# A change to a kernel

A Trainium2 kernel in raw Bass. Each change is traced through the code before it is run; then its result is given, and at the end why.

## The inputs

From the reference program:

~~~python
D_MODEL = 1024
BATCH = 1
SEQ = 256
DEPTH = 1
DEC_BATCH = 8
DEC_SEQ = 4
PAST_LEN = 2048
PAGE_SIZE = 128
D_MIX = D_MODEL
GLA_WIDTH = D_MIX // 2
GLA_HEADS = 4
GLA_DV = GLA_WIDTH // GLA_HEADS
GLA_KDIM = GLA_WIDTH // 2
GLA_DK = GLA_KDIM // GLA_HEADS
GLA_LOWRANK = 16
GLA_NORMALIZER = 16.0
HGRN_WIDTH = D_MIX - GLA_WIDTH
HGRN_EXPAND = 128
HGRN_HEADS = HGRN_WIDTH // HGRN_EXPAND
HGRN_DK = HGRN_EXPAND
HGRN_FDIM = HGRN_HEADS * HGRN_DK
HGRN_DV = HGRN_WIDTH // HGRN_HEADS
D_IN = 2 * GLA_KDIM + 2 * GLA_WIDTH + GLA_LOWRANK + 2 * HGRN_FDIM + 2 * HGRN_WIDTH
CHUNK = 64
N_EXPERTS = 32
TOP_K = 4
D_FF = D_MODEL
SWIGLU_LIMIT = 7.0
SWIGLU_ALPHA = 1.702
MOE_BLOCK = 128
PLE_DIM = 256
EPS = 1e-6
kernel_name = 'hymba_gla_hgrn2_moe_ple_step'
_drawn_inputs = setup_inputs
def setup_inputs(seed: int = 0) -> dict:
    key = jax.random.key(seed)
    ks = jax.random.split(key, 25)
    f32 = jnp.float32
    def nrm(k, shape, scale):
        return jax.random.normal(k, shape, f32) * scale
    return {
        'x_prompt': nrm(ks[0], (BATCH, SEQ, D_MODEL), 1.0),
        'x_sample': nrm(ks[1], (DEC_BATCH, DEC_SEQ, D_MODEL), 1.0),
        'p_prompt': nrm(ks[2], (DEPTH, BATCH, SEQ, PLE_DIM), 1.0),
        'p_sample': nrm(ks[3], (DEPTH, DEC_BATCH, DEC_SEQ, PLE_DIM), 1.0),
        'state_gla': nrm(ks[4], (DEPTH, DEC_BATCH, GLA_HEADS, GLA_DK, GLA_DV), 0.5),
        'state_hgrn': nrm(ks[5], (DEPTH, DEC_BATCH, HGRN_HEADS, HGRN_DK, HGRN_DV), 0.5),
        'g_mix': 1.0 + nrm(ks[6], (DEPTH, D_MODEL), 0.1),
        'w_in': nrm(ks[7], (DEPTH, D_MODEL, D_IN), D_MODEL ** -0.5),
        'w_gk2': nrm(ks[8], (DEPTH, GLA_LOWRANK, GLA_KDIM), GLA_LOWRANK ** -0.5),
        'b_gk2': nrm(ks[9], (DEPTH, GLA_KDIM), 0.1),
        'gn_gla': 1.0 + nrm(ks[10], (DEPTH, GLA_DV), 0.1),
        'lb_logits': nrm(ks[11], (DEPTH + 1, HGRN_FDIM), 0.1),
        'gn_hgrn': 1.0 + nrm(ks[12], (DEPTH, HGRN_DV), 0.1),
        'w_out': nrm(ks[13], (DEPTH, D_MIX, D_MODEL), D_MIX ** -0.5),
        'g_ffn': 1.0 + nrm(ks[14], (DEPTH, D_MODEL), 0.1),
        'w_router': nrm(ks[15], (DEPTH, D_MODEL, N_EXPERTS), D_MODEL ** -0.5),
        'b_router': nrm(ks[16], (DEPTH, N_EXPERTS), 0.01),
        'w_gu': nrm(ks[17], (DEPTH, N_EXPERTS, D_MODEL, 2 * D_FF), D_MODEL ** -0.5),
        'b_gu': nrm(ks[18], (DEPTH, N_EXPERTS, 2 * D_FF), 0.02),
        'w_dn': nrm(ks[19], (DEPTH, N_EXPERTS, D_FF, D_MODEL), D_FF ** -0.5),
        'b_dn': nrm(ks[20], (DEPTH, N_EXPERTS, D_MODEL), 0.02),
        'g_ple': 1.0 + nrm(ks[21], (DEPTH, D_MODEL), 0.1),
        'w_ple_gate': nrm(ks[22], (DEPTH, D_MODEL, D_MODEL), D_MODEL ** -0.5),
        'w_ple_proj': nrm(ks[23], (DEPTH, PLE_DIM, D_MODEL), PLE_DIM ** -0.5),
        'g_final': 1.0 + nrm(ks[24], (D_MODEL,), 0.1),
    }
def setup_inputs(seed=0):
    import zlib
    import numpy as np
    out = dict(_drawn_inputs(seed))
    spreads = {}
    factors = {'b_gu': 6.013, 'b_dn': 6.925, 'g_ple': 3.56}
    for name, (base, spread) in spreads.items():
        noise = np.random.default_rng([zlib.crc32(name.encode()), seed]).standard_normal(out[name].shape)
        drawn = base * np.exp(spread * noise) if base else spread * noise
        out[name] = __import__('jax').numpy.asarray(drawn.astype(out[name].dtype))
    for name, factor in factors.items():
        out[name] = (out[name] * factor).astype(out[name].dtype)
    return out
~~~

## The kernel

This version passes the check below. Parts that the changes do not touch are left out, as marked.

~~~python
from contextlib import ExitStack
import concourse.bass as bass
from concourse import mybir
F32 = mybir.dt.float32
I32 = mybir.dt.int32
U32 = mybir.dt.uint32
ALU = mybir.AluOpType
ACT = mybir.ActivationFunctionType
AX_X = mybir.AxisListType.X
P = 128
BANK = 512
EPS = 1e-6
SLOTS = 64
SWIGLU_LIMIT = 7.0
SWIGLU_ALPHA = 1.702
GLA_NORMALIZER = 16.0
CHUNK = 64
class Links:
    def __init__(self, eng, sem, base=0):
        self.eng, self.sem, self.base, self.n = eng, sem, base, 0
    def add(self, ins):
        self.n += 1
        ins.then_inc(self.sem, 1)
    def wait(self):
        self.eng.wait_ge(self.sem, self.base + self.n)
def build(nc, io, out):
    D = io["x_prompt"].shape[2]
    L = io["x_prompt"].shape[1]
    SB, SL = io["x_sample"].shape[:2]
    S = SB * SL
    T = L + S
    E = io["w_router"].shape[2]
    FF = io["w_dn"].shape[2]
    PLE = io["w_ple_proj"].shape[1]
    GH, GK, GV = io["state_gla"].shape[2:]
    HH, HK, HV = io["state_hgrn"].shape[2:]
    RANK = io["w_gk2"].shape[1]
    KD = D // P
    KF = FF // P
    TT = L // P
    NT = TT + 1
    NCH = L // CHUNK
    PAIRS = GH * GK // P
    HEADS = GH + HH
    KU = PAIRS + HH
    TOPK = 4
    BLOCKS = -(-T // SLOTS)
# ... lines 48 to 50 left out
    G = 4
# ... lines 52 to 60 left out
    NG = len(group_cols)
    Z_Q1, Z_K1, Z_Q2, Z_F2, Z_V, Z_I2, Z_G1, Z_G2 = 0, 2, 4, 8, 12, 16, 20, 24
    NZ = NG * G
    WSLOTS = 4
    UNITS = KD + KF // 2
    UCOLS = 2 * FF
    assert 2 * FF == 2 * D
    with ExitStack() as ctx:
        def sb(name, shape, dt=F32):
            return ctx.enter_context(nc.sbuf_tensor(name, shape, dt))
        def sem(name):
            return ctx.enter_context(nc.semaphore(name))
        ring = sb("ring", [P, UNITS * UCOLS])
        at = [0]
        def carve(*dims):
            n = 1
            for d in dims:
                n *= d
            v = ring[:, at[0]:at[0] + n]
            at[0] += n
            if len(dims) == 1:
                return v
            names = "abcd"[:len(dims)]
            return v.rearrange("p (" + " ".join(names) + ") -> p " + " ".join(names),
                               **{k: d for k, d in zip(names, dims)})
# ... lines 86 to 114 left out
        gbuf, ubuf, sbuf, hidT, xrow, yrow = (blk[:, i * bc:(i + 1) * bc] for i in range(6))
# ... lines 116 to 119 left out
        aT = sb("aT", [P, KD, T])
        acc = sb("acc", [P, KD, T])
        s0 = sb("s0", [P, 2, SB, P])
        QUAD = 4
        assert E % QUAD == 0 and KD * QUAD * SLOTS <= min(KD * T, 2 * SB * P)
        xsT = [v[:, 0:KD * QUAD * SLOTS].rearrange("p (c x s) -> p c x s", c=KD, x=QUAD)
               for v in (aT[:].rearrange("p c t -> p (c t)"), s0[:].rearrange("p i b v -> p (i b v)"))]
# ... lines 127 to 132 left out
        smp = sb("smp", [P, 2, P])
        smask = sb("smask", [P, SB])
        squares = tok[:].rearrange("p t d -> p (t d)")[:, 0:KD * T].rearrange("p (c t) -> p c t", t=T)
        pgt = blk[:, 0:2 * T].rearrange("p (i t) -> p i t", t=T)
        fin = blk[:, 2 * T:(2 + KD) * T].rearrange("p (c t) -> p c t", t=T)
        vmask = sb("vmask", [P, 2, SB, P])
        after_v = vmask[:, 1].rearrange("e b v -> e (b v)")
        lgs = after_v[0:E, 0:T]
        gateT = after_v[:, T:2 * T]
        rcol = sb("rcol", [P, NT])
        rinv = sb("rinv", [P, T])
        lnbuf = sb("lnbuf", [P, T])
        ident = sb("ident", [P, P])
        ones = sb("ones", [P, P])
        upper = sb("upper", [P, P])
        reset = sb("reset", [P, T])
        maskf = ring[:, BLOCKS * SLOTS:BLOCKS * SLOTS + P + 32]
        maski = sb("maski", [P, P + 32], I32)
        b_dn = vmask[:, 0].rearrange("e b v -> e (b v)")
        seqmask = sb("seqmask", [32, SB])
        iota_i = ring[:, 0:BLOCKS * SLOTS].bitcast(I32)
        iota1 = sb("iota1", [P, BLOCKS * SLOTS])
        eps = sb("eps", [P, 1])
        NV = 4 * KD + PAIRS + 2 * HH + 2
        vec_rows = sb("vec_rows", [NV, P])
        vecT = sb("vecT", [P, NV])
        V_MIX, V_FFN, V_PLE, V_FIN, V_BGK = 0, KD, 2 * KD, 3 * KD, 4 * KD
        V_LB = V_BGK + PAIRS
        V_GN = V_LB + 2 * HH
        lbt = sb("lbt", [P, 6, HH])
        r1w = sb("r1w", [P, KD, RANK])
        r1T = sb("r1T", [RANK, T])
        gk2 = sb("gk2", [RANK, GH * GK])
        dec = sb("dec", [P, KU, NCH + SB])
        w_rt = sb("w_rt", [P, KD, E])
        b_rt = sb("b_rt", [P, E])
        bgu = sb("bgu", [P, 2 * FF])
        ehot = sb("ehot", [P, SLOTS])
        pT = sb("pT", [P, PLE // P, T])
        w_pp = sb("w_pp", [P, PLE // P, D])
        logit = sb("logit", [P, NT, E])
        top8 = sb("top8", [P, NT, 8])
        idx8 = sb("idx8", [P, NT, 8], U32)
        idxf = sb("idxf", [P, NT, TOPK])
# ... lines 177 to 189 left out
        ps = ctx.enter_context(nc.psum_tensor("ps", [P, 8, BANK], F32))
# ... lines 191 to 204 left out
        bgu_loaded = sem("bgu_loaded")
        bdn_loaded = sem("bdn_loaded")
        gateT_done = sem("gateT_done")
        gateT_copied = sem("gateT_copied")
# ... lines 209 to 258 left out
        h_done = sem("h_done")
# ... lines 260 to 263 left out
        pp_done = sem("pp_done")
        pp_copied = sem("pp_copied")
# ... lines 266 to 273 left out
        pk_ready = sem("pk_ready")
        gate_done = sem("gate_done")
        pk_exp = sem("pk_exp")
        memb_ready = sem("memb_ready")
        rank_done = sem("rank_done")
        cnt_ready = sem("cnt_ready")
        u_loaded = [sem(f"u_loaded{i}") for i in range(UNITS)]
        u_used = sem("u_used")
        sel_ready = sem("sel_ready")
        selg_ready = sem("selg_ready")
        ehot_ready = sem("ehot_ready")
        tok_zeroed = sem("tok_zeroed")
        rows_zeroed = sem("rows_zeroed")
# ... lines 287 to 323 left out
        LOOP_G = 5
        LATE = LOOP_G * G
        LATE_HEADS = (0, 2, 3, 5)
        SQ_LAST = 1 + KD + KD // 2
        SUM_BANK = (7, 0, 5, 5)
        CB_BANK = (6, 7, 4, 5)
        LAST_BANK = (0, 6, 2, 4)
        XG_BANK = (2, 3, 6, 7)
        PAIRS_E = E // 2
        CB_ALL = (PAIRS_E - 1) * (KD // 2)
        U_ALL = E * UNITS
        def unit_src(e, c):
            if c < KD:
                return io["w_gu"][0, e, c * P:(c + 1) * P, :]
            c = 2 * (c - KD)
            return io["w_dn"][0, e, c * P:(c + 2) * P, :].rearrange("(c p) n -> p c n", p=P)
        def unit_dst(c):
            v = ring[:, c * UCOLS:(c + 1) * UCOLS]
            return v if c < KD else v.rearrange("p (c n) -> p c n", c=2)
        def most_rows(eng):
            eng.wait_ge(cnt_ready, 1)
            return eng.value_load(cnt_i[0:1, E:E + 1], min_val=0, max_val=T)
        def overflow_blocks(eng, most, body, after=None):
            n = eng.alloc_register(f"blocks_{eng.engine.name}")
            eng.reg_mov(n, 0)
            with eng.If(most > SLOTS):
                with eng.Fori(0, E) as e:
                    c = eng.value_load(cnt_i[0:1, bass.ds(e, 1)], min_val=0, max_val=T)
                    with eng.Fori(1, BLOCKS) as j:
                        with eng.If(c > j * SLOTS):
                            body(eng.snap(n, min_val=0, max_val=E * BLOCKS), e, j)
                            eng.reg_add(n, n, 1)
                if after:
                    after(eng.snap(n, min_val=1, max_val=E * BLOCKS))
        @block.sync
        def _(sp):
            cols = [(io["w_in"], c0 + j * P) for c0 in group_cols for j in range(G)]
            cols += [(io["w_out"], j * P) for j in range(KD)]
            def load_cols(i):
                w, c0 = cols[i]
                if i >= WSLOTS:
                    last = i - WSLOTS
                    if last < NZ:
                        sp.wait_ge(z_done, last + 1)
                    else:
                        sp.wait_ge(h_done, last - NZ + 1)
                sp.dma_start(wst[:, i % WSLOTS], w[0, :, c0:c0 + P].rearrange("(c p) n -> p c n", p=P)) \
                    .then_inc(w_loaded[i % WSLOTS], 16)
            def state_dram(gla, hgrn, u):
                if u < PAIRS:
                    return gla[0][:, 2 * u:2 * u + 2].rearrange("b h k v -> (h k) b v")
                return hgrn[0][:, u - PAIRS].rearrange("b k v -> k b v")
            def load_state(u):
                sp.dma_start(states[u], state_dram(io["state_gla"], io["state_hgrn"], u)).then_inc(state_loaded[u], 16)
            for i in range(LATE + G):
                load_cols(i)
                if i == NZ // 2:
                    for u in range(2):
                        load_state(u)
            sp.wait_ge(att_done, HEADS)
            for u in range(2, KU):
                load_state(u)
            for i in range(LATE + G, NZ):
# ... lines 387 to 393 left out
                    load_cols(NZ + LATE_HEADS.index(h))
                if h >= GH or h % 2 == 1:
                    u = h // 2 if h < GH else h - GH + PAIRS
                    sp.wait_ge(su_used, h + 1)
                    sp.dma_start(state_dram(out[4], out[5], u), states[u]).then_inc(s0_stored, 16)
            sp.wait_ge(su_done, HEADS)
            sp.dma_start(b_dn[0:E, :], io["b_dn"][0]).then_inc(bdn_loaded, 16)
            sp.wait_ge(o_ready, HEADS)
            sp.wait_ge(sp_stored, 16 * 2)
            sp.wait_ge(s0_stored, 16 * KU)
            for c in range(UNITS):
                if c < KD - WSLOTS:
                    load_cols(NZ + WSLOTS + c)
                sp.dma_start(unit_dst(c), unit_src(0, c)).then_inc(u_loaded[c], 16)
            for e in range(1, E):
                for c in range(UNITS):
                    sp.wait_ge(u_used, (e - 1) * UNITS + c + 1)
                    sp.dma_start(unit_dst(c), unit_src(e, c)).then_inc(u_loaded[c], 16)
            most = most_rows(sp)
            def load_block(n, e, j):
                sp.wait_ge(u_used, U_ALL)
                sp.wait_ge(ov_sel, n * 2 + 1)
                for c in range(UNITS):
                    sp.dma_start(unit_dst(c), unit_src(e, c)).then_inc(u_loaded[c], 16)
            def reload_last(n):
                sp.wait_ge(ov_added, n * KD)
                sp.dma_start(unit_dst(UNITS - 1), unit_src(E - 1, UNITS - 1)).then_inc(u_loaded[UNITS - 1], 16)
            overflow_blocks(sp, most, load_block, reload_last)
            for c in range(KD // 2):
                sp.wait_ge(u_used, U_ALL - UNITS + c + 1)
                sp.dma_start(ring[:, c * UCOLS:(c + 1) * UCOLS].rearrange("p (c n) -> p c n", c=2),
                             io["w_ple_gate"][0, 2 * c * P:(2 * c + 2) * P, :].rearrange("(c p) n -> p c n", p=P)) \
                    .then_inc(pg_loaded, 16)
            for t in range(TT):
                sp.wait_ge(out_copied[t], 1)
                sp.dma_start(out[0][0, t * P:(t + 1) * P, :], tok[:, t, :]).then_inc(out_stored, 16)
            sp.wait_ge(out_copied[TT], 2)
# ... lines 431 to 433 left out
        def _(pool):
# ... lines 435 to 444 left out
            pool.affine_select(out=ident[:], in_=ident[:], compare_op=ALU.not_equal, fill=1.0, base=0,
                               pattern=[[-1, P]], channel_multiplier=1).then_inc(consts_ready, 1)
            pool.dma_start(bgu[0:E, :], io["b_gu"][0]).then_inc(bgu_loaded, 16)
            pool.affine_select(out=upper[:], in_=ones[:], compare_op=ALU.is_gt, fill=0.0, base=0,
                               pattern=[[1, P]], channel_multiplier=-1).then_inc(consts_ready, 1)
# ... lines 450 to 474 left out
            pool.memset(rankp[:], 0.0).then_inc(rows_zeroed, 1)
            pool.memset(vmask[:], 0.0).then_inc(rows_zeroed, 1)
            pool.wait_ge(rows_zeroed, 2)
            pool.wait_ge(qk_ready, 1)
# ... lines 479 to 492 left out
        def _(act):
# ... lines 494 to 513 left out
            def inv_rms(k):
                act.wait_ge(ss_ready, k + 1)
                to, src = (slice(0, E), slice(E, 2 * E)) if k == 1 else (slice(0, P), slice(0, P))
                lk.add(act.activation(lnbuf[to], ps[src, SUM_BANK[k], 0:T], ACT.Ln, bias=eps[src, 0:1], scale=1.0 / D))
                lk.wait()
                act.activation(rinv[to], lnbuf[to], ACT.Exp, scale=-0.5).then_inc(rinv_ready, 1)
# ... lines 520 to 532 left out
            def copy_groups(g0, g1):
                with act.Fori(g0, g1) as g:
                    for j in range(G):
                        act.wait_ge(z_done, g * G + (j + 1))
                        act.copy(z[:, bass.ds(g * G + j, 1), :], ps[:, j:j + 1, 0:T]).then_inc(z_copied, 1)
# ... lines 538 to 553 left out
            act.wait_ge(z_copied, LATE)
            act.activation(acc[:, 0:G, :], z[:, Z_I2:Z_I2 + G, :], ACT.Sigmoid).then_inc(sig_ready, 1)
            def copy_late(i, bank):
                act.wait_ge(z_done, LATE + i + 1)
                act.copy(z[:, LATE + i, :], ps[:, bank, 0:T]).then_inc(z_copied, 1)
            for i in range(G):
                copy_late(i, (6, 7, 0, 1)[i])
            act.wait_ge(z_copied, LATE + G)
            act.wait_ge(v_ready, 1)
            act.activation(acc[:, 0:G, :], z[:, Z_G1:Z_G1 + G, :], ACT.Sigmoid).then_inc(sig_ready, 1)
            def heads_rinv(i):
                act.wait_ge(oss_ready, 4 * (i + 1))
                a = osq[:, 4 * i:4 * (i + 1), :]
                lk.add(act.activation(a, ps[:, 0:4, 0:T], ACT.Ln, bias=eps[:, 0:1], scale=1.0 / P))
                lk.wait()
                act.activation(a, a, ACT.Exp, scale=-0.5).then_inc(orinv_ready, 1)
            for h in range(HEADS):
                act.wait_ge(o_done, h + 1)
                act.copy(o_raw[:, h, :], ps[:, 4, 0:T]).then_inc(o_copied, 1)
                act.activation(osq[:, h, :], ps[:, 4, 0:T], ACT.Square).then_inc(osq_ready, 1)
                if h in LATE_HEADS:
# ... lines 575 to 585 left out
            act.wait_ge(rc_done, 1)
            act.copy(rcol[:, 0:TT], ps[:, 1, 0:TT * P:P]).then_inc(rc_copied, 1)
            act.copy(rcol[0:S, TT:NT], ps[0:S, 1, TT * P:TT * P + 1]).then_inc(rc_copied, 1)
            act.wait_ge(rc_copied, 2)
            for t, (t0, n) in enumerate(tiles):
                act.wait_ge(xn_done, t + 1)
                act.activation(tok[0:n, t, :], ps[0:n, 2 + 2 * t:4 + 2 * t, :].rearrange("p b n -> p (b n)"), ACT.Copy,
                               scale=rcol[0:n, t:t + 1]).then_inc(xn_copied, 1)
            act.wait_ge(pk_ready, 1)
            act.activation(pk[:], pk[:], ACT.Exp).then_inc(pk_exp, 1)
            act.wait_ge(gateT_done, 1)
            act.copy(gateT[0:E, :], ps[0:E, 0, 0:T]).then_inc(gateT_copied, 1)
            def copy_gathered(g, j):
                act.wait_ge(xg_done, QUAD * g + j + 1)
                bank = XG_BANK[j] if g == 0 else 2
                act.copy(xsT[g % 2][:, 2 * j:2 * j + 2].rearrange("p c x s -> p (c x s)"), ps[:, bank, :]).then_inc(xs_copied, 1)
            def copy_rows(e):
                act.wait_ge(u_used, (e + 1) * UNITS)
                to = y2[e // 2 % 2][(e % 2) * SLOTS:(e % 2 + 1) * SLOTS]
                for half in range(2):
                    act.copy(to[:, half * BANK:(half + 1) * BANK], ps[half * SLOTS:(half + 1) * SLOTS, 5, :]).then_inc(yr_copied, 1)
            for j in range(QUAD):
                copy_gathered(0, j)
            for e in range(E):
# ... lines 610 to 613 left out
                act.wait_ge(hT_done, e + 1)
                act.copy(hidT, ps[:, 3, :]).then_inc(hT_copied, 1)
                if e + QUAD < E:
                    copy_gathered(e // QUAD + 1, e % QUAD)
                if e % 2 == 1:
                    act.wait_ge(st_done, e // 2 + 1)
                    act.copy(selT[:], ps[:, 3, 0:T]).then_inc(st_copied, 1)
                if e < KD:
                    act.wait_ge(pp_done, e + 1)
                    act.copy(acc[:, e, :], ps[:, 4, 0:T]).then_inc(pp_copied, 1)
            copy_rows(E - 1)
            most = most_rows(act)
            def extra_block(n, e, j):
                act.wait_ge(ov_xs_done, n + 1)
                act.copy(xrow, ps[:, 2, :]).then_inc(ov_xs_copied, 1)
                act.wait_ge(ov_xT_done, n + 1)
                act.copy(xsel, ps[:, 3, :]).then_inc(ov_xT_copied, 1)
                act.wait_ge(ov_gate, n + 1)
                act.activation(sbuf, gbuf, ACT.Sigmoid, scale=SWIGLU_ALPHA).then_inc(ov_sig, 1)
                act.wait_ge(ov_hT_done, n + 1)
                act.copy(hidT, ps[:, 4, :]).then_inc(ov_hT_copied, 1)
                act.wait_ge(ov_st_done, n + 1)
                act.copy(selT1, ps[:, 4, 0:T]).then_inc(ov_st_copied, 1)
                act.wait_ge(ov_y_done, n + 1)
                act.copy(yrow, ps[:, 5, :]).then_inc(ov_y_copied, 1)
                act.wait_ge(ov_added, n * KD + KD)
            overflow_blocks(act, most, extra_block)
# ... lines 641 to 653 left out
            act.wait_ge(rc_done, 2)
            act.copy(rcol[:, 0:TT], ps[:, 1, 0:TT * P:P]).then_inc(rc_copied, 1)
            act.copy(rcol[0:S, TT:NT], ps[0:S, 1, TT * P:TT * P + 1]).then_inc(rc_copied, 1)
            act.wait_ge(rc_copied, 4)
            act.activation(tok[:, 0, :], ps[:, 6:8, :].rearrange("p b n -> p (b n)"), ACT.Copy, scale=rcol[:, 0:1]) \
                .then_inc(out_copied[0], 1)
            act.activation(tok[0:S, TT, 0:BANK], ps[0:S, 4, :], ACT.Copy, scale=rcol[0:S, TT:NT]).then_inc(out_copied[TT], 1)
        @block.tensor
        def _(pe):
            def mm(o, lhsT, rhs, start, stop):
                return pe.matmul(o, lhsT, rhs, start=start, stop=stop, skip_group_check=True)
            pe.wait_ge(consts_ready, 2)
# ... lines 666 to 673 left out
            def project_chunk(j, a):
                for c in range(KD):
                    if a is acc and j == 0:
                        pe.wait_ge(xg0_ready, c + 1)
                    ins = mm(ps[:, j, 0:T], wst[:, j, c, :], a[:, c, :], c == 0, c == KD - 1)
                ins.then_inc(z_done, 1)
# ... lines 680 to 712 left out
            def project_late(i, bank):
                pe.wait_ge(w_loaded[i % G], 16 * (LOOP_G + i // G + 1))
                for c in range(KD):
                    ins = mm(ps[:, bank, 0:T], wst[:, i % G, c, :], aT[:, c, :], c == 0, c == KD - 1)
                ins.then_inc(z_done, 1)
# ... lines 718 to 760 left out
            def unit(h):
                return h // 2 if h < GH else h - GH + PAIRS
            def q_decayed(h):
                return qb_pad[:, unit(h), h % 2, :] if h < GH else e_b[:, unit(h), :]
# ... lines 765 to 774 left out
            def head_sums(h):
                pe.wait_ge(osq_ready, h + 1)
                if h == 0:
                    pe.wait_ge(smp_ready, 2)
                if h == 4:
                    pe.wait_ge(orinv_ready, 1)
                mm(ps[:, h % 4, 0:T], ones[:], osq[:, h, :], True, True).then_inc(oss_ready, 1)
# ... lines 782 to 810 left out
            def stream_chunk(c):
                pe.wait_ge(sq_ready, 1 + c + 1)
                pe.wait_ge(xg_ready, c + 1)
                ins = mm(ps[E:2 * E, SUM_BANK[1], 0:T], ones[:, 0:E], squares[:, c, :], c == 0, c == KD - 1)
                if c == KD - 1:
                    ins.then_inc(ss_ready, 1)
                ins = mm(ps[0:E, 1, 0:T], w_rt[:, c, :], aT[:, c, :], c == 0, c == KD - 1)
                if c == KD - 1:
                    ins.then_inc(lg_done, 1)
            def project_out(c, h0, h1):
                for h in range(h0, h1):
                    ins = mm(ps[:, 4 + c % 4, 0:T], wst[:, (NZ + c) % WSLOTS, h, :], acc[:, h, :], h == 0, h == HEADS - 1)
                return ins
# ... lines 824 to 851 left out
            def rinv_columns(bank):
                for t, (t0, n) in enumerate(tiles):
                    ins = pe.transpose(ps[0:n, bank, t * P:t * P + E], rinv[0:E, t0:t0 + n], ident[0:E, 0:E])
                ins.then_inc(rc_done, 1)
# ... lines 856 to 869 left out
            ins.then_inc(gateT_done, 1)
            pe.wait_ge(gateT_copied, 1)
            pe.wait_ge(xn_copied, NT)
            pe.wait_ge(bdn_loaded, 16)
            pe.wait_ge(bgu_loaded, 16)
            pe.wait_ge(tok_zeroed, 2)
            pe.wait_ge(rows_zeroed, 2)
            def halves(bank, lhsT, rhs0, rhs1, start, stop):
                mm(ps[0:SLOTS, bank, :], lhsT, rhs0, start, stop)
                return mm(ps[SLOTS:P, bank, :], lhsT, rhs1, start, stop)
            def gather_chunk(g, c):
                j = c // 2
                if c % 2 == 0:
                    if g:
                        pe.wait_ge(xs_copied, QUAD * g + j)
                    if j == 0:
                        pe.wait_ge(sel_ready, g + 1)
# ... lines 887 to 893 left out
            def combine(p, c, bank):
                ins = mm(ps[:, bank, 0:T], y2[p % 2][:, c * P:(c + 1) * P], selT[:], True, p > 0)
                if p == 0:
                    ins = mm(ps[:, bank, 0:T], b_dn[:, c * P:(c + 1) * P], gateT, False, True)
                return ins
            def combine_half(p, half):
                pe.wait_ge(yr_copied, 4 * p + 4)
                pe.wait_ge(st_copied, p + 1)
                if 4 * p + 2 * half:
                    pe.wait_ge(rows_added, 4 * p + 2 * half)
                if half:
                    pe.wait_ge(yr_copied, 4 * p + 6)
                for i in (2, 3, 0, 1):
                    ins = combine(p, 4 * half + i, CB_BANK[i])
                    if i % 2:
                        ins.then_inc(cb_done, 1)
            def bias(e):
                pe.wait_ge(ehot_ready, e + 1)
                for b in range(2):
                    halves(b, ehot[:], bgu[:, b * FF:b * FF + BANK], bgu[:, b * FF + BANK:(b + 1) * FF], True, False)
            def gate_up(e, c):
                pe.wait_ge(u_loaded[c], 16 * e + 16)
                if e % QUAD == 0 and c % 2 == 0:
                    pe.wait_ge(xs_copied, e + c // 2 + 1)
                for b in range(2):
                    w0 = c * UCOLS + b * FF
                    ins = halves(b, xsT[e // QUAD % 2][:, c, e % QUAD, :], ring[:, w0:w0 + BANK], ring[:, w0 + BANK:w0 + FF],
                                 False, c == KD - 1)
                ins.then_inc(u_used, 1)
            for c in range(4):
                gather_chunk(0, c)
            for e in range(E):
                g, j = e // QUAD, e % QUAD
# ... lines 927 to 944 left out
                pe.wait_ge(hT_copied, e + 1)
                if e:
                    pe.wait_ge(yr_copied, 2 * e)
                if e >= 2:
                    pe.wait_ge(rows_added, 2 * (e - 2) + 1)
                for c in range(KF // 2):
                    pe.wait_ge(u_loaded[KD + c], 16 * e + 16)
                    for k in range(2):
                        kc = 2 * c + k
                        x0 = (kc % (KF // 2)) * P + (kc // (KF // 2)) * SLOTS
                        w0 = (KD + c) * UCOLS + k * D
                        ins = halves(5, hidT[:, x0:x0 + SLOTS], ring[:, w0:w0 + BANK], ring[:, w0 + BANK:w0 + D],
                                     kc == 0, kc == KF - 1)
                    ins.then_inc(u_used, 1)
                    if c == 1 and e % 2 == 1:
                        pe.wait_ge(selg_ready, g + 1)
                        for t, (t0, m) in enumerate(tiles):
                            ins = pe.transpose(ps[:, 3, t0:t0 + m], selg[0:m, t, j - 1:j + 1, :].rearrange("p a s -> p (a s)"),
                                               ident[0:m, 0:m])
                        ins.then_inc(st_done, 1)
                    if c == 2 and e < KD:
                        if e:
                            pe.wait_ge(pp_copied, e)
                        for k in range(PLE // P):
                            ins = mm(ps[:, 4, 0:T], w_pp[:, k, e * P:(e + 1) * P], pT[:, k, :], k == 0, k == PLE // P - 1)
                        ins.then_inc(pp_done, 1)
                if e < KD:
                    pe.wait_ge(pp_copied, e + 1)
            most = most_rows(pe)
            def extra_block(n, e, j):
                pe.wait_ge(yr_copied, 2 * E)
                pe.wait_ge(st_copied, PAIRS_E)
                pe.wait_ge(rows_added, CB_ALL)
                pe.wait_ge(ov_sel, n * 2 + 1)
                for t, (t0, m) in enumerate(tiles):
                    ins = halves(2, sel[0:m, t, 0, :], tok[0:m, t, 0:D // 2], tok[0:m, t, D // 2:D], t == 0, t == NT - 1)
                ins.then_inc(ov_xs_done, 1)
                for b in range(2):
                    halves(b, ehot[:], bgu[:, b * FF:b * FF + BANK], bgu[:, b * FF + BANK:(b + 1) * FF], True, False)
                pe.wait_ge(ov_xs_copied, n + 1)
                for c in range(KD // 2):
                    ins = pe.transpose(ps[:, 3, c * P:(c + 1) * P], xrow[:, c * P:(c + 1) * P], ident[:])
                ins.then_inc(ov_xT_done, 1)
                pe.wait_ge(ov_xT_copied, n + 1)
                for c in range(KD):
                    x0 = (c % (KD // 2)) * P + (c // (KD // 2)) * SLOTS
                    pe.wait_ge(u_loaded[c], n * 16 + (16 * E + 16))
                    for b in range(2):
                        w0 = c * UCOLS + b * FF
                        ins = halves(b, xsel[:, x0:x0 + SLOTS], ring[:, w0:w0 + BANK], ring[:, w0 + BANK:w0 + FF], False, c == KD - 1)
                ins.then_inc(ov_gu_done, 1)
                pe.wait_ge(ov_hid, n + 1)
                for c in range(KF // 2):
                    ins = pe.transpose(ps[:, 4, c * P:(c + 1) * P], ubuf[:, c * P:(c + 1) * P], ident[:])
                ins.then_inc(ov_hT_done, 1)
                pe.wait_ge(ov_hT_copied, n + 1)
                pe.wait_ge(ov_sel, n * 2 + 2)
                for t, (t0, m) in enumerate(tiles):
                    ins = pe.transpose(ps[:, 4, t0:t0 + m], selg[0:m, t, 0:2, :].rearrange("p a s -> p (a s)"), ident[0:m, 0:m])
                ins.then_inc(ov_st_done, 1)
                for c in range(KF // 2):
                    pe.wait_ge(u_loaded[KD + c], n * 16 + (16 * E + 16))
                    for k in range(2):
                        kc = 2 * c + k
                        x0 = (kc % (KF // 2)) * P + (kc // (KF // 2)) * SLOTS
                        w0 = (KD + c) * UCOLS + k * D
                        ins = halves(5, hidT[:, x0:x0 + SLOTS], ring[:, w0:w0 + BANK], ring[:, w0 + BANK:w0 + D],
                                     kc == 0, kc == KF - 1)
                ins.then_inc(ov_y_done, 1)
                pe.wait_ge(ov_st_copied, n + 1)
                pe.wait_ge(ov_y_copied, n + 1)
                for c in range(KD):
                    if c:
                        pe.wait_ge(ov_added, n * KD + c)
                    r = slice((c // (KD // 2)) * SLOTS, (c // (KD // 2) + 1) * SLOTS)
                    x0 = (c % (KD // 2)) * P
                    mm(ps[:, 6, 0:T], yrow[r, x0:x0 + P], selT1[r, :], True, True).then_inc(ov_cb_done, 1)
                pe.wait_ge(ov_added, n * KD + KD)
            overflow_blocks(pe, most, extra_block)
# ... lines 1024 to 1030 left out
            def final_chunk(c):
                if c == 0:
                    pe.wait_ge(rinv_ready, 3)
                pe.wait_ge(sq_ready, SQ_LAST + c + 1)
                ins = mm(ps[:, SUM_BANK[3], 0:T], ones[:], squares[:, c, :], c == 0, c == KD - 1)
                if c == KD - 1:
                    ins.then_inc(ss_ready, 1)
                pe.wait_ge(fin_ready, c + 1)
                for t, (t0, n) in enumerate(tiles):
                    if t < TT or c < KD // 2:
                        b = (6, 2, 4)[t] + c // 4
                        pe.transpose(ps[0:n, b, (c % 4) * P:(c % 4 + 1) * P], fin[:, c, t0:t0 + n], ident[:])
            pe.wait_ge(pg_loaded, 16 * (KD // 2))
            pe.wait_ge(rows_added, CB_ALL + 1)
            for c in range(KD):
                if c >= 2:
                    pe.wait_ge(pg_scaled, c - 1)
                for i in range(KD):
                    k = i
                    if c == 0:
                        pe.wait_ge(xg_ready, KD + i + 1)
                    ins = mm(ps[:, c % 2, 0:T], ring[:, k * D + c * P:k * D + (c + 1) * P], aT[:, k, :], i == 0, i == KD - 1)
                ins.then_inc(pg_done, 1)
                if c == 0:
                    pe.wait_ge(sq_ready, SQ_LAST)
                    for k in range(KD):
                        ins = mm(ps[:, SUM_BANK[2], 0:T], ones[:], squares[:, k, :], k == 0, k == KD - 1)
                    ins.then_inc(ss_ready, 1)
# ... lines 1059 to 1068 left out
        def _(dve):
# ... lines 1070 to 1076 left out
            for c in range(KD):
                if c % 2 == 0:
                    dve.wait_ge(xT_copied_a, c // 2 + 1)
                else:
                    dve.wait_ge(xT_copied_v, c // 2 + 1)
                dve.tensor_scalar(acc[:, c, :], hT[:, c, :], vecT[:, V_MIX + c:V_MIX + c + 1], None, ALU.mult).then_inc(xg0_ready, 1)
            l0, l1 = vecT[:, V_LB:V_LB + HH], vecT[:, V_LB + HH:V_LB + 2 * HH]
            lk.add(dve.tensor_tensor(lbt[:, 0], l0, l1, ALU.max))
# ... lines 1085 to 1089 left out
            for c in range(KD):
                dve.tensor_tensor(aT[:, c, :], acc[:, c, :], rinv[:], ALU.mult).then_inc(norm_ready, 1)
            for j in range(G):
                dve.wait_ge(z_done, j + 1)
# ... lines 1094 to 1126 left out
            def by_chunk(a):
                return ((a[:, :, 0:L].rearrange("p u (n c) -> p u n c", c=CHUNK), NCH, CHUNK),
                        (a[:, :, L:T].rearrange("p u (n c) -> p u n c", c=SL), SB, SL))
# ... lines 1130 to 1209 left out
            def sample_state(h):
                u = h // 2 if h < GH else h - GH + PAIRS
                st = states[u]
                if h >= GH or h % 2 == 0:
                    lk.add(dve.tensor_tensor(st, st, dec[:, u, NCH:NCH + SB].unsqueeze(2).to_broadcast([P, SB, P]), ALU.mult))
                    lk.wait()
                r = slice((h % 2) * GK, (h % 2 + 1) * GK) if h < GH else slice(0, P)
                dve.wait_ge(su_done, h + 1)
                src = ps[r, 6:8, :].rearrange("p b (s v) -> p (b s) v", v=P)
                dve.tensor_tensor(st[r], st[r], src, ALU.add).then_inc(su_used, 1)
            def head_norm(h):
                dve.wait_ge(orinv_ready, h // 4 + 1)
                gn = vecT[:, V_GN + (h >= GH):V_GN + (h >= GH) + 1]
                lk.add(dve.scalar_tensor_tensor(o_raw[:, h, :], o_raw[:, h, :], gn, osq[:, h, :], ALU.mult, ALU.mult))
                lk.wait()
                dve.tensor_tensor(acc[:, h, :], o_raw[:, h, :], z[:, Z_G1 + h, :], ALU.mult).then_inc(o_ready, 1)
# ... lines 1226 to 1287 left out
            def select(g):
                dve.tensor_tensor(sel[:], iota1[:, 0:SLOTS].unsqueeze(1).unsqueeze(1).to_broadcast([P, NT, QUAD, SLOTS]),
                                  rankp[:, :, g * QUAD:(g + 1) * QUAD].unsqueeze(3).to_broadcast([P, NT, QUAD, SLOTS]),
                                  ALU.is_equal).then_inc(sel_ready, 1)
            def hot(e):
                dve.tensor_copy(ehot[:], ident[:, e:e + 1].to_broadcast([P, SLOTS])).then_inc(ehot_ready, 1)
            def add_half(p, half):
                k = 4 * p + 2 * half
                if k:
                    dve.wait_ge(rows_added, k)
                dve.wait_ge(cb_done, k + 1)
                a = hT[:, 4 * half + 2:4 * half + 4, :]
                dve.tensor_tensor(a, a, ps[:, CB_BANK[2]:CB_BANK[2] + 2, 0:T], ALU.add).then_inc(rows_added, 1)
                dve.wait_ge(cb_done, k + 2)
                a = hT[:, 4 * half:4 * half + 2, :]
                dve.tensor_tensor(a, a, ps[:, CB_BANK[0]:CB_BANK[0] + 2, 0:T], ALU.add).then_inc(rows_added, 1)
# ... lines 1304 to 1334 left out
            def extra_block(n, e, j):
                dve.wait_ge(selg_ready, E // QUAD)
                dve.wait_ge(hid_ready, E)
                dve.wait_ge(rows_added, CB_ALL)
                dve.wait_ge(st_done, PAIRS_E)
                slot = iota1[:, bass.ds(j * SLOTS, SLOTS)]
                dve.tensor_tensor(sel[:, :, 0, :], slot.unsqueeze(1).to_broadcast([P, NT, SLOTS]),
                                  rankp[:, :, bass.ds(e, 1)].to_broadcast([P, NT, SLOTS]), ALU.is_equal).then_inc(ov_chain, 1)
                dve.wait_ge(ov_chain, n * 4 + 1)
                dve.tensor_copy(ehot[:], ident[:, bass.ds(e, 1)].to_broadcast([P, SLOTS])).then_inc(ov_sel, 1)
                for a, b, m in ((0, TT, P), (TT, NT, S)):
                    ins = dve.tensor_tensor(selg[0:m, a:b, 0:2, :], sel[0:m, a:b, 0, :].unsqueeze(2).to_broadcast([m, b - a, 2, SLOTS]),
                                            gate_e[0:m, a:b, bass.ds(e, 1)].unsqueeze(2).to_broadcast([m, b - a, 2, SLOTS]),
                                            ALU.mult)
                ins.then_inc(ov_sel, 1)
                dve.wait_ge(ov_gu_done, n + 1)
                dve.tensor_scalar(gbuf, ps[:, 0, :], SWIGLU_LIMIT, None, ALU.min).then_inc(ov_gate, 1)
                dve.tensor_scalar(ubuf, ps[:, 1, :], -SWIGLU_LIMIT, SWIGLU_LIMIT, ALU.max, ALU.min).then_inc(ov_chain, 1)
                dve.wait_ge(ov_chain, n * 4 + 2)
                dve.scalar_tensor_tensor(ubuf, ubuf, 1.0, gbuf, ALU.add, ALU.mult).then_inc(ov_chain, 1)
                dve.wait_ge(ov_chain, n * 4 + 3)
                dve.wait_ge(ov_sig, n + 1)
                dve.tensor_tensor(ubuf, ubuf, sbuf, ALU.mult).then_inc(ov_hid, 1)
                for c in range(KD):
                    dve.wait_ge(ov_cb_done, n * KD + (c + 1))
                    dve.tensor_tensor(hT[:, c, :], hT[:, c, :], ps[:, 6, 0:T], ALU.add).then_inc(ov_added, 1)
                dve.wait_ge(ov_added, n * KD + KD)
                dve.wait_ge(ov_sel, n * 2 + 2)
                dve.nop().then_inc(ov_chain, 1)
                dve.wait_ge(ov_chain, n * 4 + 4)
# ... lines 1365 to 1374 left out
            def finish(c):
                dve.wait_ge(pg_sig, c + 1)
                lk.add(dve.tensor_tensor(pgt[:, c % 2], pgt[:, c % 2], acc[:, c, :], ALU.mult))
                lk.wait()
                dve.tensor_tensor(hT[:, c, :], hT[:, c, :], pgt[:, c % 2], ALU.add).then_inc(h3_ready, 1)
                dve.wait_ge(h3_ready, c + 1)
                dve.tensor_scalar(fin[:, c, :], hT[:, c, :], vecT[:, V_FIN + c:V_FIN + c + 1], None, ALU.mult) \
                    .then_inc(fin_ready, 1)
# ... lines 1383 to 1393 left out
_INS = ["x_prompt", "x_sample", "p_prompt", "p_sample", "state_gla", "state_hgrn", "g_mix", "w_in", "w_gk2", "b_gk2",
        "gn_gla", "lb_logits", "gn_hgrn", "w_out", "g_ffn", "w_router", "b_router", "w_gu", "b_gu", "w_dn", "b_dn",
        "g_ple", "w_ple_gate", "w_ple_proj", "g_final"]
def kernel(**inputs):
# ... lines 1398 to 1401 left out
    arrays, io = {}, {}
    for name in _INS:
        a = np.ascontiguousarray(inputs[name])
        arrays[f"in_{name}"] = a
        io[name] = nc.dram_tensor(f"in_{name}", a.shape, mybir.dt.from_np(a.dtype), kind="ExternalInput").ap()
# ... lines 1407 to 1409 left out
    out = [nc.dram_tensor(f"out_{i}", tuple(s), F32, kind="ExternalOutput").ap() for i, s in enumerate(shapes)]
# ... lines 1411 to 1414 left out
~~~

## The check

Each version is built for the chip and then run in the instruction-level simulator with its race detector on. The run must end, and the outputs must be finite and agree with the reference within bounds. A version can fail by a data race, a semaphore race, a deadlock, NaN or inf, wrong values, a read of memory that it has not written, or a refusal by the build. The simulator fills memory that was never written with NaN and refuses most reads of bytes that still belong to an earlier tile.

## Change 1, to the kernel above

~~~diff
--- before.py
+++ after.py
@@ -136,19 +136,16 @@
         pgt = blk[:, 0:2 * T].rearrange("p (i t) -> p i t", t=T)
         fin = blk[:, 2 * T:(2 + KD) * T].rearrange("p (c t) -> p c t", t=T)
         vmask = sb("vmask", [P, 2, SB, P])
-        after_v = vmask[:, 1].rearrange("e b v -> e (b v)")
-        lgs = after_v[0:E, 0:T]
-        gateT = after_v[:, T:2 * T]
         rcol = sb("rcol", [P, NT])
         rinv = sb("rinv", [P, T])
         lnbuf = sb("lnbuf", [P, T])
+        lgs = lnbuf[0:E, :]
         ident = sb("ident", [P, P])
         ones = sb("ones", [P, P])
         upper = sb("upper", [P, P])
         reset = sb("reset", [P, T])
         maskf = ring[:, BLOCKS * SLOTS:BLOCKS * SLOTS + P + 32]
         maski = sb("maski", [P, P + 32], I32)
-        b_dn = vmask[:, 0].rearrange("e b v -> e (b v)")
         seqmask = sb("seqmask", [32, SB])
         iota_i = ring[:, 0:BLOCKS * SLOTS].bitcast(I32)
         iota1 = sb("iota1", [P, BLOCKS * SLOTS])
@@ -167,6 +164,8 @@
         w_rt = sb("w_rt", [P, KD, E])
         b_rt = sb("b_rt", [P, E])
         bgu = sb("bgu", [P, 2 * FF])
+        b_dn = bgu[E:2 * E, 0:D]
+        gateT = bgu[E:2 * E, D:D + T]
         ehot = sb("ehot", [P, SLOTS])
         pT = sb("pT", [P, PLE // P, T])
         w_pp = sb("w_pp", [P, PLE // P, D])
@@ -337,9 +336,29 @@
                 return io["w_gu"][0, e, c * P:(c + 1) * P, :]
             c = 2 * (c - KD)
             return io["w_dn"][0, e, c * P:(c + 2) * P, :].rearrange("(c p) n -> p c n", p=P)
+        slots = [ring[:, c * UCOLS:(c + 1) * UCOLS] for c in range(UNITS)]
+        slots.append(vmask[:].rearrange("p i b v -> p (i b v)"))
+        slots.append(acc[:].rearrange("p c t -> p (c t)")[:, 0:UCOLS])
+        V_SLOT, A_SLOT = UNITS, UNITS + 1
+        PP0 = E - KD
+        slot_of, before = [], []
+        queue = [(i, None) for i in range(UNITS + 2)]
+        for u in range(U_ALL):
+            i, prev = queue.pop(0)
+            if i == A_SLOT and u >= (PP0 - 2) * UNITS:
+                i, prev = queue.pop(0)
+            slot_of.append(i)
+            before.append(prev)
+            queue.append((i, u))
+        last_use = {i: u for u, i in enumerate(slot_of)}
+        assert last_use[A_SLOT] < PP0 * UNITS
+        pg_slots = sorted((i for i in range(UNITS)), key=lambda i: last_use[i])[0:KD // 2]
+        def weights(e, c):
+            return slots[slot_of[e * UNITS + c]]
+        def as_unit(v, c):
+            return v if c < KD else v.rearrange("p (c n) -> p c n", c=2)
         def unit_dst(c):
-            v = ring[:, c * UCOLS:(c + 1) * UCOLS]
-            return v if c < KD else v.rearrange("p (c n) -> p c n", c=2)
+            return as_unit(slots[c], c)
         def most_rows(eng):
             eng.wait_ge(cnt_ready, 1)
             return eng.value_load(cnt_i[0:1, E:E + 1], min_val=0, max_val=T)
@@ -377,6 +396,9 @@
                 sp.dma_start(states[u], state_dram(io["state_gla"], io["state_hgrn"], u)).then_inc(state_loaded[u], 16)
             for i in range(LATE + G):
                 load_cols(i)
+                if i == G:
+                    sp.wait_ge(bgu_loaded, 16)
+                    sp.dma_start(b_dn, io["b_dn"][0]).then_inc(bdn_loaded, 16)
                 if i == NZ // 2:
                     for u in range(2):
                         load_state(u)
@@ -397,7 +419,6 @@
                     sp.wait_ge(su_used, h + 1)
                     sp.dma_start(state_dram(out[4], out[5], u), states[u]).then_inc(s0_stored, 16)
             sp.wait_ge(su_done, HEADS)
-            sp.dma_start(b_dn[0:E, :], io["b_dn"][0]).then_inc(bdn_loaded, 16)
             sp.wait_ge(o_ready, HEADS)
             sp.wait_ge(sp_stored, 16 * 2)
             sp.wait_ge(s0_stored, 16 * KU)
@@ -405,10 +426,13 @@
                 if c < KD - WSLOTS:
                     load_cols(NZ + WSLOTS + c)
                 sp.dma_start(unit_dst(c), unit_src(0, c)).then_inc(u_loaded[c], 16)
-            for e in range(1, E):
-                for c in range(UNITS):
-                    sp.wait_ge(u_used, (e - 1) * UNITS + c + 1)
-                    sp.dma_start(unit_dst(c), unit_src(e, c)).then_inc(u_loaded[c], 16)
+            for u in range(UNITS, U_ALL):
+                e, c = u // UNITS, u % UNITS
+                if u == A_SLOT:
+                    sp.wait_ge(h_done, KD)
+                if before[u] is not None:
+                    sp.wait_ge(u_used, before[u] + 1)
+                sp.dma_start(as_unit(weights(e, c), c), unit_src(e, c)).then_inc(u_loaded[c], 16)
             most = most_rows(sp)
             def load_block(n, e, j):
                 sp.wait_ge(u_used, U_ALL)
@@ -420,8 +444,8 @@
                 sp.dma_start(unit_dst(UNITS - 1), unit_src(E - 1, UNITS - 1)).then_inc(u_loaded[UNITS - 1], 16)
             overflow_blocks(sp, most, load_block, reload_last)
             for c in range(KD // 2):
-                sp.wait_ge(u_used, U_ALL - UNITS + c + 1)
-                sp.dma_start(ring[:, c * UCOLS:(c + 1) * UCOLS].rearrange("p (c n) -> p c n", c=2),
+                sp.wait_ge(u_used, last_use[pg_slots[c]] + 1)
+                sp.dma_start(slots[pg_slots[c]].rearrange("p (c n) -> p c n", c=2),
                              io["w_ple_gate"][0, 2 * c * P:(2 * c + 2) * P, :].rearrange("(c p) n -> p c n", p=P)) \
                     .then_inc(pg_loaded, 16)
             for t in range(TT):
@@ -594,7 +618,7 @@
             act.wait_ge(pk_ready, 1)
             act.activation(pk[:], pk[:], ACT.Exp).then_inc(pk_exp, 1)
             act.wait_ge(gateT_done, 1)
-            act.copy(gateT[0:E, :], ps[0:E, 0, 0:T]).then_inc(gateT_copied, 1)
+            act.copy(gateT, ps[0:E, 0, 0:T]).then_inc(gateT_copied, 1)
             def copy_gathered(g, j):
                 act.wait_ge(xg_done, QUAD * g + j + 1)
                 bank = XG_BANK[j] if g == 0 else 2
@@ -618,9 +642,9 @@
                 if e % 2 == 1:
                     act.wait_ge(st_done, e // 2 + 1)
                     act.copy(selT[:], ps[:, 3, 0:T]).then_inc(st_copied, 1)
-                if e < KD:
-                    act.wait_ge(pp_done, e + 1)
-                    act.copy(acc[:, e, :], ps[:, 4, 0:T]).then_inc(pp_copied, 1)
+                if e >= PP0:
+                    act.wait_ge(pp_done, e - PP0 + 1)
+                    act.copy(acc[:, e - PP0, :], ps[:, 4, 0:T]).then_inc(pp_copied, 1)
             copy_rows(E - 1)
             most = most_rows(act)
             def extra_block(n, e, j):
@@ -916,8 +940,8 @@
                 if e % QUAD == 0 and c % 2 == 0:
                     pe.wait_ge(xs_copied, e + c // 2 + 1)
                 for b in range(2):
-                    w0 = c * UCOLS + b * FF
-                    ins = halves(b, xsT[e // QUAD % 2][:, c, e % QUAD, :], ring[:, w0:w0 + BANK], ring[:, w0 + BANK:w0 + FF],
+                    w, w0 = weights(e, c), b * FF
+                    ins = halves(b, xsT[e // QUAD % 2][:, c, e % QUAD, :], w[:, w0:w0 + BANK], w[:, w0 + BANK:w0 + FF],
                                  False, c == KD - 1)
                 ins.then_inc(u_used, 1)
             for c in range(4):
@@ -952,8 +976,8 @@
                     for k in range(2):
                         kc = 2 * c + k
                         x0 = (kc % (KF // 2)) * P + (kc // (KF // 2)) * SLOTS
-                        w0 = (KD + c) * UCOLS + k * D
-                        ins = halves(5, hidT[:, x0:x0 + SLOTS], ring[:, w0:w0 + BANK], ring[:, w0 + BANK:w0 + D],
+                        w, w0 = weights(e, KD + c), k * D
+                        ins = halves(5, hidT[:, x0:x0 + SLOTS], w[:, w0:w0 + BANK], w[:, w0 + BANK:w0 + D],
                                      kc == 0, kc == KF - 1)
                     ins.then_inc(u_used, 1)
                     if c == 1 and e % 2 == 1:
@@ -962,14 +986,15 @@
                             ins = pe.transpose(ps[:, 3, t0:t0 + m], selg[0:m, t, j - 1:j + 1, :].rearrange("p a s -> p (a s)"),
                                                ident[0:m, 0:m])
                         ins.then_inc(st_done, 1)
-                    if c == 2 and e < KD:
-                        if e:
-                            pe.wait_ge(pp_copied, e)
+                    if c == 2 and e >= PP0:
+                        i = e - PP0
+                        if i == 0:
+                            pe.wait_ge(u_used, last_use[A_SLOT] + 1)
                         for k in range(PLE // P):
-                            ins = mm(ps[:, 4, 0:T], w_pp[:, k, e * P:(e + 1) * P], pT[:, k, :], k == 0, k == PLE // P - 1)
+                            ins = mm(ps[:, 4, 0:T], w_pp[:, k, i * P:(i + 1) * P], pT[:, k, :], k == 0, k == PLE // P - 1)
                         ins.then_inc(pp_done, 1)
-                if e < KD:
-                    pe.wait_ge(pp_copied, e + 1)
+                if e >= PP0:
+                    pe.wait_ge(pp_copied, e - PP0 + 1)
             most = most_rows(pe)
             def extra_block(n, e, j):
                 pe.wait_ge(yr_copied, 2 * E)
@@ -1049,7 +1074,7 @@
                     k = i
                     if c == 0:
                         pe.wait_ge(xg_ready, KD + i + 1)
-                    ins = mm(ps[:, c % 2, 0:T], ring[:, k * D + c * P:k * D + (c + 1) * P], aT[:, k, :], i == 0, i == KD - 1)
+                    ins = mm(ps[:, c % 2, 0:T], slots[pg_slots[k // 2]][:, (k % 2) * D + c * P:(k % 2) * D + (c + 1) * P], aT[:, k, :], i == 0, i == KD - 1)
                 ins.then_inc(pg_done, 1)
                 if c == 0:
                     pe.wait_ge(sq_ready, SQ_LAST)
~~~

### Trace

1. The hunks, in order.
- Buffers: `lgs` moves from `vmask` to `lnbuf[0:E, :]`. `b_dn` and `gateT` move to partitions 32..63 of `bgu`, columns 0..1023 and 1024..1311.
- Schedule: `slots` has 12 ring slots, `vmask` as slot 12 and `acc` as slot 13. `slot_of`, `before`, `last_use`, `pg_slots`, `weights` and `as_unit` are new.
- SP: the `b_dn` load moves to `i == G` behind `bgu_loaded`. Weight loads from unit 12 on wait for `before[u]` where it is not None, and unit 13 waits for `h_done`. The `w_ple_gate` loads use `pg_slots`.
- ACT: `gateT` is copied whole, and the `acc` copies move to e = 24..31.
- PE: gate/up and down weights come from `weights`. The pp matmuls (bank 4) move to e >= 24, and the final gate matmuls read `pg_slots`.

2. Sizes. UCOLS = 2048. `vmask` holds 2*8*128 = 2048 columns. `acc` holds 8*288 = 2304, of which 2048 are taken. `bgu` has 2048 columns and `gateT` ends at 1312. `lnbuf` is [128, 288] and `lgs` needs [32, 288]. No allocation is added, so space does not grow.

3. Do the new contents of `bgu` spoil `bias`? It contracts all 128 rows of `ehot` and `bgu`. `ehot` is a column of `ident`, zero outside row e < 32, so rows 32..63 contribute zero times finite values. PE waits for `gateT_copied` and `bdn_loaded` before this. The first fill of rows 32..127 of `bgu` lies in left-out lines; the passing code already read those rows. Whether that fill is ordered before the SP load rests on `sp.wait_ge(bgu_loaded, 16)` and unseen Pool lines.

4. Is `combine` legal? `b_dn[:, c*P:(c+1)*P]` is [32, 128] and `gateT` is [32, 288], both starting at partition 32, so K = 32 sits in one row group. The ACT copy from PSUM partitions 0..31 to 32..63 is a shift of one quadrant, and `inv_rms(1)` already shifts by one quadrant the other way. Values are unchanged.

5. `lgs` in `lnbuf`: `inv_rms(1)` writes `lnbuf[0:E]` and reads it in the Exp before `rinv_ready`. The writer and readers of `lgs` are left out. The next visible `lnbuf` write is `inv_rms(2)`, behind the third `ss_ready`, which PE raises after all experts. Nothing printed contradicts the reuse.

6. The schedule by hand.
- Units 0..13 take slots 0..13 with `before` None. Unit 14 takes slot 0 with `before` 0; unit 26 takes slot 12 with `before` 12.
- Slot 13 gets units 13, 27, ..., 251. At u = 265 it is popped and dropped, since 265 >= 22*12 = 264. Unit 265 takes slot 0 with `before` 252.
- From there 13 slots rotate, and unit 383 is in slot (383-265) mod 13 = 1.
- Last uses: slot 2 at 371, 3 at 372, 4 at 373, 5 at 374, ..., 11 at 380, 12 at 381, 0 at 382, 1 at 383. So `pg_slots` = [2, 3, 4, 5].
- The assert 251 < 288 holds.

7. Are the bytes of a slot safe? Unit 14 overwrites slot 0 after `u_used` >= 1, raised by the last matmul on unit 0. Unit 12 into `vmask` follows `su_done` HEADS, as the old `b_dn` load did. Unit 13 into `acc` follows `h_done` KD, after `project_out` has read `acc`; other readers in left-out lines cannot be judged. Slot reuse closes on `sp.wait_ge(u_used, before[u] + 1)`.

8. Do the loads keep their semaphores apart? The slots grew to 14, but the increment is still `.then_inc(u_loaded[c], 16)` with c = u % 12, and there are 12 such semaphores. Unit u + 12 shares the semaphore of unit u. In the old code the load of (e, c) waited for `u_used` >= (e-1)*12 + c + 1, so unit u had been consumed, hence landed, before unit u + 12 was issued.

9. First trip. Unit 0 is issued on `u_loaded[0]`. Units 1..11 follow, then unit 12, also on `u_loaded[0]`, with `before[12]` None. Between them SP waits only for `h_done` values (through `load_cols`), never for `u_loaded[0]` or `u_used`. PE waits for `u_loaded[0]` >= 16 in `gate_up(0, 0)`. Up to 32 increments can be outstanding on that semaphore when unit 12 is issued. Unit 13 shares `u_loaded[1]` with unit 1 and waits only for `h_done` KD.

10. Middle trip. Unit 26 (e = 2, c = 2) needs `u_used` >= 13, that is unit 12 consumed. Unit 14 (e = 1, c = 2), on the same `u_loaded[2]`, is consumed two units later and may still be in flight. PE waits there for 32; unit 2 gave 16, and the rest can be a mix of units 14 and 26. Last trip: once 13 slots rotate, unit 383 (c = 11) needs `before` = 370, while unit 371 (c = 11) is the one just after it, again possibly unlanded.

11. Does the common SP queue order them? The Trainium skill's DMA page says it does not: each DMA runs on up to 16 engines that finish independently, completion is not FIFO per issuing engine, and two DMAs in flight on one semaphore let an early completion of the second fill the count for the first. It asks for one semaphore per in-flight slot. So `pe.wait_ge(u_loaded[c], 16 * e + 16)` can be met by different increments. The matmul could then read unlanded weights, but the ambiguous wait is the root.

12. The pp move. At e = 24, i = 0, PE waits for `u_used` >= 252, already given by its own work at e = 20. `pp_done` runs 1..8, matched by ACT at e = 24..31. Bank 4 is released by the end-of-iteration `pp_copied` wait, and the `rows_added` wait 2*(e-2)+1 covers the DVE read of banks 4 and 5. PE reaches the final gate only after `pp_copied` 8, so `finish` reads finished `acc` through `pg_done`. No deadlock.

13. Final gate weights: k = 5 reads slot `pg_slots[2]` = 4 at column offset 1024 + c*128, which matches the c = 2 load of rows 512..767. `reload_last` writes slot 11, outside `pg_slots`. `load_block` waits for `U_ALL` and PE uses ring slots 0..11 there, which match `unit_dst`.

14. Weighing. Sizes, values and slot reuse hold as far as printed. The fault is two loads in flight on one `u_loaded[c]`, as with units 14 and 26, because nothing orders unit 26 behind the landing of unit 14. It lies in the program's order, not in rare timing. The forecast is a report of a semaphore race at the `u_loaded` waits; the residual doubt is whether the detector treats loads of one queue as ordered.

Verdict before the run: it fails with a semaphore race (chance of passing: 17 in 100).

### Result

The version failed with a semaphore race.

~~~text
SemaphoreRace: PE (I-2499) waits for semaphore $200 u_loaded3 >= 16, which can be met by SP (I-151) (incremented it to 16) and also by SP (I-166) (incremented it to 32): on hardware the wait may pass after either.
~~~

## Trying a fix

Steps 8 to 11 found it. PE I-2499 is the unit 3 wait; SP I-151 and I-166 load units 3 and 15 on `u_loaded3`. Unit 15 takes slot 1, so `before[15]` is 1. A repair must order each load after the previous landing on its semaphore, keeping all 14 slots.

~~~diff
--- before.py
+++ after.py
@@ -431,4 +431,5 @@
                 if u == A_SLOT:
                     sp.wait_ge(h_done, KD)
+                sp.wait_ge(u_loaded[c], 16 * e)
                 if before[u] is not None:
                     sp.wait_ge(u_used, before[u] + 1)
~~~

Before unit u is issued, its semaphore has had exactly e loads, so 16 * e means all of them landed. The new increments are then ordered after those that PE's earlier wait counted. A landing needs no later SP work, so no deadlock arises, and neither memory nor semaphores grow. The residual risk is a fault hidden so far in left-out uses of `acc`, `vmask`, `lnbuf` or the fill of `bgu`. Chance of passing: 82 in 100.

The patched version passed the check.

The run confirms that one wait for the previous landing on `u_loaded[c]` is enough for the check; the patched version was not run on a chip. The patch cures the fault. All 14 slots stay, but at most 12 expert weight loads are in flight. "A repair must order each load after the previous landing" is too narrow: a semaphore for each slot, as step 11 asks, would also do. The overflow loads need no such line: `load_block` waits for `u_used` >= `U_ALL` and for `ov_sel`, which follows the end of the block before, and `reload_last` waits for `ov_added`.

## Why change 1 failed

The rule is in the Trainium skill's DMA page: two DMAs in flight on one semaphore can fill each other's count. An uncounted increment is safe when it is ordered after the wait or after the increments that the wait counted. In the passing kernel `sp.wait_ge(u_used, (e - 1) * UNITS + c + 1)` gave the first order. A chip could multiply by partly landed weights (not run).

The trace in hindsight. The forecast was right. Steps 8, 10 and 11 decided it, and they hold. The trace worked units 0/12, 14/26 and 371/383, not the pair in the message, but the last two are the same fault. Why the checker did not name units 0 and 12 is not settled. The result settles the doubt in step 14 for this pair: the increments of units 3 and 15, two loads from one SP queue, are not taken as ordered. Steps 3, 5 and 7 rested on left-out lines for the `bgu` fill, `lgs` and other `acc` readers, and step 12 partly so; the patched version keeps those moves and passes the check.

To carry over. When a change deepens a DMA prefetch or reassigns its buffers, check each wait on a completion semaphore: a load that the wait does not count is safe when it is ordered after that wait, or after the landing of all the loads that it counts. That the target buffer is free is not enough. Loads that one wait counts together, as `pe.wait_ge(pg_loaded, 16 * (KD // 2))` does, may be in flight together.
